# A change to a kernel

A Trainium2 kernel in raw Bass. Each change is traced through the code before it is run; then its result is given, and at the end why.

## The inputs

From the reference program:

~~~python
D_MODEL = 1024
BATCH = 1
SEQ = 1024
DEPTH = 2
N_A = DEPTH // 2
N_B = DEPTH - N_A
N_HEADS = 16
HEAD_DIM = D_MODEL // N_HEADS
CONV_WIDTH = 3
D_FF = ((8 * D_MODEL // 3 + 255) // 256) * 256
DILATED_GROUPS = ((128, 1), (512, 4), (2048, 16))
BLOCK = 128
EPS = 1e-6
kernel_name = "yoco_shortconv_dilated_alibi_trunk"
_drawn_inputs = setup_inputs
def setup_inputs(seed: int = 0) -> dict:
    key = jax.random.key(seed)
    ks = jax.random.split(key, 12)
    f32 = jnp.float32
    nrm = lambda k, shape, fan_in: jax.random.normal(k, shape, f32) * (fan_in ** -0.5)
    return {
        "x": jax.random.normal(ks[0], (BATCH, SEQ, D_MODEL), f32),
        "norm_g": 1.0 + 0.05 * jax.random.normal(ks[1], (DEPTH, 4, D_MODEL), f32),
        "conv_in_w": nrm(ks[2], (N_A, D_MODEL, 3 * D_MODEL), D_MODEL),
        "conv_w": nrm(ks[3], (N_A, CONV_WIDTH, D_MODEL), CONV_WIDTH),
        "conv_out_w": nrm(ks[4], (N_A, D_MODEL, D_MODEL), D_MODEL),
        "kv_norm_g": 1.0 + 0.05 * jax.random.normal(ks[5], (D_MODEL,), f32),
        "kv_w": nrm(ks[6], (D_MODEL, 2 * D_MODEL), D_MODEL),
        "q_w": nrm(ks[7], (N_B, D_MODEL, D_MODEL), D_MODEL),
        "o_w": nrm(ks[8], (N_B, D_MODEL, D_MODEL), D_MODEL),
        "ffn_in_w": nrm(ks[9], (DEPTH, D_MODEL, 2 * D_FF), D_MODEL),
        "ffn_out_w": nrm(ks[10], (DEPTH, D_FF, D_MODEL), D_FF),
    }
def setup_inputs(seed=0):
    import zlib
    import numpy as np
    out = dict(_drawn_inputs(seed))
    spreads = {}
    factors = {}
    for name, (base, spread) in spreads.items():
        noise = np.random.default_rng([zlib.crc32(name.encode()), seed]).standard_normal(out[name].shape)
        drawn = base * np.exp(spread * noise) if base else spread * noise
        out[name] = __import__('jax').numpy.asarray(drawn.astype(out[name].dtype))
    for name, factor in factors.items():
        out[name] = (out[name] * factor).astype(out[name].dtype)
    return out
~~~

## The kernel

This version passes the check below. Parts that the changes do not touch are left out, as marked.

~~~python
from contextlib import ExitStack
import numpy as np
import concourse.bass as bass
from concourse import mybir
F32 = mybir.dt.float32
F32R = mybir.dt.float32r
BF16 = mybir.dt.bfloat16
F16 = mybir.dt.float16
I32 = mybir.dt.int32
ALU = mybir.AluOpType
ACT = mybir.ActivationFunctionType
P = 128
HALF = 512
# ... lines 14 to 45 left out
        self.at = {pm: q for q, pm in enumerate(rounds)}
        self.last = {p: max(q for q, pm in enumerate(rounds) if pm[0] == p) for p in range(7)}
# ... lines 48 to 92 left out
        self.sem = sem
# ... lines 94 to 98 left out
    def at(self, phase, count):
        return self.sem, count + self.start[phase]
def trunk(nc, x, norm_g, conv_in_w, conv_w, conv_out_w, kv_norm_g, kv_w, q_w, o_w,
          ffn_in_w, ffn_out_w, out):
    _, SEQ, D = x.shape
# ... lines 104 to 107 left out
    HT = TT // 2
    HD = 64
    PAIRS = D // P
    STEPS = 2 * TT
    CHUNK = KT * P
    LEADS = 2 * 3 + HT
# ... lines 114 to 123 left out
    with ExitStack() as ctx:
        sem = lambda name: ctx.enter_context(nc.semaphore(name))
        keep = lambda name, shape, dt=F32: ctx.enter_context(nc.sbuf_tensor(name, [P, *shape], dt))
        ident = keep("ident", [P])
# ... lines 128 to 139 left out
        rden = keep("rden", [2])
# ... lines 141 to 144 left out
        def at(kb, name, shape, dt=F32):
            return nc.alloc_sbuf_tensor_at(name, [P, *shape], dt, offset=base + int(kb * KB))
# ... lines 147 to 150 left out
        x_lo = at(80, "x_lo", [KT, SEQ], F32R)
        y_hi = at(0, "y_hi", [KT, SEQ], F32R)
        y_lo_end = at(32, "y_lo_end", [KT // 2, SEQ], F32R)
# ... lines 154 to 165 left out
        y_lo_start = at(152, "y_lo_start", [KT // 2, SEQ], F32R)
# ... lines 167 to 179 left out
        u = at(204, "u", [SEQ + 2])
# ... lines 181 to 185 left out
        hid = at(204, "hid", [2, SEQ])
        hid_mix = [at(212 + 2 * i, f"hid_mix{i}", [HALF]) for i in range(2)]
        g_post = at(216, "g_post", [D])
        att = {"pt": at(8, "pt", [2, 2, SEQ], F32R),
               "v_split": [at((40, 168)[i], f"v_split{i}", [TT, 2, P], F32R) for i in range(2)],
               "k_stack": at(24, "k_stack", [2, 2, SEQ], F32R),
               "k_parts": at(152, "k_parts", [2, SEQ], F32R),
# ... lines 193 to 200 stand in the diff
        def w_split(n):
            if n < chunk0["attn"]:
# ... lines 203 to 219 left out
        psum = ctx.enter_context(nc.psum_tensor("banks", [P, 8, HALF], F32))
        bank = lambda b: psum[:, b, :]
        two_banks = lambda b: psum[:, b:b + 2, :].rearrange("p a c -> p (a c)")
# ... lines 223 to 234 left out
        spilled, stored = sem("spilled"), sem("stored")
        k_stacked = [sem(f"k_stacked{e}") for e in range(2)]
        q_stacked = [sem(f"q_stacked{e}") for e in range(2)]
        def signal(name, **per_phase):
            return Signal(sem(name), per_phase)
# ... lines 240 to 254 left out
        lead_turned = signal("lead_turned", attn=LEADS)
        v_turned = signal("v_turned", attn=2 * PAIRS)
# ... lines 257 to 263 stand in the diff
        mix_scaled = signal("mix_scaled", **with_left)
        down_hi = signal("down_hi", **of_down(2 * QN))
# ... lines 266 to 279 left out
        tc_hi_done = signal("tc_hi_done", norm1=3 * HT, norm3=3 * HT)
        lead_hi = signal("lead_hi", attn=LEADS)
        k_hi_done = signal("k_hi_done", attn=2 * PAIRS)
        q_hi_done = signal("q_hi_done", attn=2 * PAIRS)
        v_done = signal("v_done", attn=2 * PAIRS)
# ... lines 285 to 291 stand in the diff
        mix_first = signal("mix_first", conv_out=TT, oproj=TT)
        mix_done = signal("mix_done", conv_out=TT, oproj=TT, down0=TT, down1=TT)
# ... lines 294 to 323 left out
        lead_lo = signal("lead_lo", attn=LEADS)
        k_lo_done = signal("k_lo_done", attn=2 * PAIRS)
        q_lo_done = signal("q_lo_done", attn=2 * PAIRS)
# ... lines 327 to 335 stand in the diff
        c12_sum = signal("c12_sum", **of_down(HT))
        left_gained = signal("left_gained", **of_down(HT))
# ... lines 338 to 372 left out
        def place(s, last=False):
            if last and s >= 0:
                return 0, s // HT % 2, s % HT + HT * (s // TT)
            return s // STEPS, s % STEPS // TT, s % TT
        def apart(s, last):
# ... lines 378 to 419 left out
        def tile_finished(eng, ph, p, i):
            if i < HT - 1:
                eng.wait_ge(*down_tile.at(ph, (HT - 1) * plan.ends.index(p) + i + 1))
            else:
                eng.wait_ge(*down_done.at(ph, plan.last[p] + 1))
# ... lines 425 to 453 left out
        SCORE, PROB, OUT, TURN, PROJ = 0, 2, 4, 5, 6
# ... lines 455 to 465 left out
        def _(sp):
# ... lines 467 to 609 left out
            def stack_keys(r, e):
                moving, fixed = r
                sp.wait_ge(*k_lo_done.at("attn", moving * 2 + (2 * fixed + 2)))
# ... lines 613 to 617 left out
                for b in range(2):
                    sp.dma_start(att["k_stack"][b * HD:(b + 1) * HD, e].bitcast(F32),
                                 att["k_parts"][e * HD:(e + 1) * HD].bitcast(F32)).then_inc(k_stacked[e], 16)
            def stack_queries(r, h):
                moving, fixed = r
                cols = slice(h * HALF, (h + 1) * HALF)
                for e in range(2):
                    if e == 0:
                        sp.wait_ge(*q_lo_done.at("attn", moving * 2 + (2 * fixed + h + 1)))
# ... lines 627 to 636 left out
            def stack_first():
                for e in range(2):
                    sp.wait_ge(*k_lo_done.at("attn", 2))
                    for b in range(2):
                        sp.dma_start(att["k_stack"][b * HD:(b + 1) * HD, e].bitcast(F32),
                                     att["k_parts"][e * HD:(e + 1) * HD].bitcast(F32)).then_inc(k_stacked[e], 16)
                load_projection(5, 0)
                for h in range(2):
                    sp.wait_ge(*q_lo_done.at("attn", h + 1))
                    for e in range(2):
                        for b in range(2):
                            sp.dma_start(att["q_stack"][b * HD:(b + 1) * HD, e,
                                                        h * HALF:(h + 1) * HALF].bitcast(F32),
                                         att["q_parts"][e * HD:(e + 1) * HD, b].bitcast(F32)) \
# ... lines 651 to 678 left out
                sp.dma_start(out[0, t * P:(t + 1) * P, :], resid[:, t, :]).then_inc(stored, 16)
            sp.wait_ge(stored, 16 * TT)
# ... lines 681 to 687 stand in the diff
                passes = [(w, a, k) for w, a in ((0, x_hi), (0, x_lo), (1, x_hi))
                          for k in range(KT)]
                for i, (w, a, k) in enumerate(passes):
                    mm = pe.matmul(bank(out_bank), w_of[:, w, k * P:(k + 1) * P],
                                   a[:, k, h * HALF:(h + 1) * HALF],
                                   start=(i == 0), stop=(i == len(passes) - 1))
                    if i == len(passes) - 1:
                        mm.then_inc((chunk_done if h else half_done).sem, 1)
# ... lines 696 to 721 left out
            def turn_tile(ph, t, src):
# ... lines 723 to 726 left out
                for k in range(KT):
                    mm = pe.transpose(psum[:, b + k // 4, (k % 4) * P:(k % 4 + 1) * P],
                                      src[:, k, :], ident[:])
                mm.then_inc(xt_turned.sem, 1)
# ... lines 731 to 748 left out
            def turn_output(t):
                if t == HT:
                    pe.wait_ge(*o_done.at("attn", STEPS * (PAIRS - 1) + STEPS - HT + 1))
                    pe.wait_ge(*mix_first.at("oproj", HT - 1 + 1))
                else:
                    pe.wait_ge(*o_done.at("attn", STEPS * PAIRS))
# ... lines 755 to 757 left out
                for k in range(KT):
                    mm = pe.transpose(psum[:, b + k // 4, (k % 4) * P:(k % 4 + 1) * P],
                                      by_tile(resid[:, t, :])[:, k, :], ident[:])
                mm.then_inc(xt_turned.sem, 1)
            def turn_lead(j):
                t0, q, many = lead(j)
                if many == 1:
                    pe.wait_ge(*o_done.at("attn", STEPS * (PAIRS - 1) + HT + t0 + 1))
                pe.wait_ge(*lead_lo.at("attn", j))
                for t in range(many):
                    for k in range(2):
                        mm = pe.transpose(lead_banks(j)[:, t, k, :],
                                          by_tile(resid[:, t0 + t, :])[:, 2 * q + k, :], ident[:])
                mm.then_inc(lead_turned.sem, 1)
            token_rows = {"conv_out": (lambda k: y_hi[:, k], y_lo_rows),
                          "oproj": (lambda k: x_hi[:, k], lambda k: x_lo[:, k])}
            def tile_chunk(ph, norm_ph, c, t):
                half, q = c % KT // HT, c % HT
                last = q == HT - 1
# ... lines 777 to 784 left out
                elif q == 0 and ph == "oproj" and half:
                    pe.wait_ge(*(max_done if t < 2 else pl_done).at("attn", STEPS * PAIRS))
                elif ph == "oproj" and not half and t < HT:
                    pe.wait_ge(*lead_lo.at("attn", 7 + t if last else 3 * (t // 2) + q + 1))
                    if q == 0 and t < 2:
                        pe.wait_ge(*q_lo_done.at("attn", 2 * PAIRS - 1 + t))
# ... lines 791 to 794 left out
                for i, (a, w, k) in enumerate(passes):
                    mm = pe.matmul(bank(token_bank(ph, half, t)), a(2 * q + k)[:, t * P:(t + 1) * P],
# ... lines 797 to 799 left out
                if t % HT == HT - 1:
                    mm.then_inc(chunk_done.sem, 1)
                elif last:
                    mm.then_inc(tok_done.sem, 1)
# ... lines 804 to 839 left out
            def up_product(ph, norm_ph, n, p):
# ... lines 841 to 858 left out
                for i, (a, b, q) in enumerate(passes):
                    mm = pe.matmul(bank(b_out), up_split[:, p, a, q * P:(q + 1) * P],
                                   block(RIGHT_OF[p], b)[:, q, :],
                                   start=(i == 0), stop=(i == len(passes) - 1))
                mm.then_inc(up_done.sem, 1)
# ... lines 864 to 869 left out
            def down_layer(ph, norm_ph, turning):
                up = ph.replace("down", "up")
                NP = plan.pairs
# ... lines 873 to 889 left out
                def tile_product(q, i):
                    p, m = plan.product(q)
                    b_out = down_bank(p in (M5, M4, M7, M2), i)
                    first, last = (m == NP - 1, m == 0) if p == M6 else (m == 0, m == NP - 1)
# ... lines 894 to 897 left out
                    for j, (a, b) in enumerate(passes):
                        mm = pe.matmul(bank(b_out), side[:, a, 0, i * P:(i + 1) * P], side[:, b, 1, :],
                                       start=(p in (M3, M5, M1, M2) and first and j == 0),
                                       stop=(last and j == len(passes) - 1), skip_group_check=True)
                    if i == HT - 1 and q < QN - 2:
                        mm.then_inc(down_done.sem, 1)
                    elif i == HT - 1 and q == QN - 1:
                        mm.then_inc(down_done.sem, 2)
                    elif i < HT - 1 and last:
                        mm.then_inc(down_tile.sem, 1)
# ... lines 908 to 920 left out
            def project(r, i):
# ... lines 922 to 925 left out
                if i == 0:
# ... lines 927 to 929 left out
                    if pos == 0:
                        pe.wait_ge(*q_lo_done.at("attn", done - 1))
                    elif pos == 1:
                        pe.wait_ge(*q_lo_done.at("attn", done))
                    elif pos in (2, 4):
                        pe.wait_ge(*k_lo_done.at("attn", done + pos // 2))
                    else:
                        pe.wait_ge(*vv_lo.at("attn", done + pos // 2))
                n, k = i // KT, i % KT
                w, a = ((0, x_hi), (0, x_lo), (1, x_hi))[n]
                mm = pe.matmul(bank(PROJ + pos % 2), w_split(chunk0["attn"] + c)[:, w, k * P:(k + 1) * P],
                               a[:, k, h * HALF:(h + 1) * HALF],
                               start=(i == 0), stop=(i == PER_HALF - 1))
                if i == PER_HALF - 1:
                    mm.then_inc((chunk_done if h else half_done).sem, 1)
            def turn_values(r, h, b=PROJ + 1):
                moving, fixed = r
                before = moving * 2 + (2 * fixed + h)
                pe.wait_ge(*v_done.at("attn", before + 1))
                pe.wait_ge(*vv_lo.at("attn", before))
                for j in range(4):
                    mm = pe.transpose(psum[:, b, j * P:(j + 1) * P],
                                      att["v_t"][:, j * P:(j + 1) * P], ident[:])
                mm.then_inc(v_turned.sem, 1)
            def attend(a, s0, s1, filled, last=False):
                moving, fixed = a
                steps = moving * STEPS + fixed * STEPS
                def scores(s):
                    over, e, i = place(s, last)
                    pair = fixed + over
                    n_keys = (i + 1) * P
                    pe.wait_ge(*max_done.at("attn", steps + s - apart(s, last)))
                    if i % 4 == 0:
                        halves = moving * 2 + (2 * pair + 1 + i // 4)
                        pe.wait_ge(q_stacked[e], halves * 32)
                    if i == 0:
                        pe.wait_ge(k_stacked[e], moving * 32 + (pair + 1) * 32)
                    b = SCORE + apart(s, last)
                    for lo in range(0, n_keys, HALF):
                        hi = min(lo + HALF, n_keys)
                        for n in range(2):
                            mm = pe.matmul(psum[:, b + lo // HALF, 0:hi - lo],
                                           att["q_stack"][:, e, i * P:(i + 1) * P],
                                           att["k_stack"][:, e, n, lo:hi],
                                           start=(n == 0), stop=(n == 1))
                    mm.then_inc(s_done.sem, 1)
                def turn_probs(s):
                    _, _, i = place(s, last)
                    pe.wait_ge(*exp_done.at("attn", steps + (s + 1)))
                    b = PROB
                    pe.wait_ge(*pl_done.at("attn", steps + s))
                    if last and s == TT:
                        pe.wait_ge(*lead_lo.at("attn", 6))
                    for j in range(i + 1):
                        mm = pe.transpose(psum[:, b + j // 4, (j % 4) * P:(j % 4 + 1) * P],
                                          att["scores"][:, s % 2, j * P:(j + 1) * P], ident[:])
                    mm.then_inc(p_turned.sem, 1)
                def outputs(s):
                    over, e, i = place(s, last)
# ... lines 989 to 1007 stand in the diff
                        tile_chunk("oproj", "norm3", c, t)
# ... lines 1009 to 1015 stand in the diff
                        turn_probs(s)
                        if s < LEADS:
# ... lines 1018 to 1029 stand in the diff
                    turn_output(HT + 1)
                    return
                for s in range(s0, s1):
# ... lines 1033 to 1035 left out
                    def fill(r0, r1):
                        for i in range(first + r0 * RUN, first + r1 * RUN):
                            project(nxt, i)
# ... lines 1039 to 1046 stand in the diff
                    fill(min(third, runs), min(2 * third, runs))
                    if s in TURNED_AT:
                        turn_values(nxt, TURNED_AT[s])
                    fill(min(2 * third, runs), runs)
            def project_first(pos, i):
                part, h = OPENING[pos]
                if i == 0:
                    if h == 0:
                        pe.wait_ge(*lo_ready.at("attn", part + 1))
                    if pos == 2:
                        pe.wait_ge(*xl_ready.at("norm2", TT))
                        pe.wait_ge(*k_lo_done.at("attn", 1))
                    elif pos == 3:
                        pe.wait_ge(*v_done.at("attn", 1))
                    elif pos == 4:
                        pe.wait_ge(*k_lo_done.at("attn", 2))
                    elif pos == 5:
                        pe.wait_ge(*q_lo_done.at("attn", 1))
                n, k = i // KT, i % KT
                w, a = ((0, x_hi), (0, x_lo), (1, x_hi))[n]
                mm = pe.matmul(bank(PROJ + pos % 2),
# ... lines 1068 to 1070 left out
                if i == PER_HALF - 1:
                    mm.then_inc((chunk_done if h else half_done).sem, 1)
            pe.wait_ge(*xl_ready.at("norm2", TT // 2))
            for i in range(6 * PER_HALF):
                if i in TURNS:
                    turn("norm2", TURNS[i])
                if i in (3 * PER_HALF + KT, 5 * PER_HALF + KT):
                    turn_values((0, 0), i // PER_HALF // 2 - 1, TURN)
# ... lines 1079 to 1081 left out
            for n in range(2):
                mm = pe.matmul(psum[:, SCORE, 0:P], att["q_stack"][:, 0, 0:P],
                               att["k_stack"][:, 0, n, 0:P], start=(n == 0), stop=(n == 1))
            mm.then_inc(s_done.sem, 1)
            attend((0, 0), 0, 2, STEPS)
            pe.wait_ge(*vv_lo.at("attn", 2))
# ... lines 1088 to 1094 left out
            down_layer("down1", "norm4", False)
        @program.scalar
        def _(act):
# ... lines 1098 to 1104 stand in the diff
                    return
                s = n % RAW_RING
                if chunk0["attn"] <= n < chunk0["oproj"] + 2:
                    act.wait_ge(w_scaled.sem, moving + (n - chunk0["attn"] + 1
                                                        + w_scaled.start["attn"]))
# ... lines 1110 to 1120 left out
                elif n == chunk0["oproj"] + KT - 1:
                    act.wait_ge(*pv_done.at("attn", STEPS * PAIRS))
# ... lines 1123 to 1126 left out
                act.copy(w_split(n)[:, 0, :], raw(n)).then_inc(hi_ready.sem, 1)
# ... lines 1128 to 1132 left out
            def high_part(ph, t):
                act.wait_ge(*xt_turned.at(ph, t + 1))
                act.copy(tile_of(x_hi, t), by_tile(two_banks(turn_bank(ph, t)))) \
                    .then_inc(xh_ready.sem, 1)
            def lead_high(j):
                act.wait_ge(*lead_turned.at("attn", j + 1))
                act.copy(lead_rows(x_hi, j), lead_banks(j)).then_inc(lead_hi.sem, 1)
            def output_high(t):
                act.wait_ge(*xt_turned.at("oturn", t - HT + 1))
                act.copy(tile_of(x_hi, t), by_tile(two_banks(turn_bank("oturn", t)))) \
# ... lines 1143 to 1149 left out
            def t3_high(ph, t):
                act.wait_ge(*t3_done.at(ph, t + 1))
                act.copy(in_block(T3_X, 0, t), in_rows(t3, t)).then_inc(t3_hi_done.sem, 1)
            def xr_high(ph, t):
                act.wait_ge(*xt_turned.at(ph, t + 1))
                act.copy(in_rows(xr, t), half_bank(turn_bank(ph, t))).then_inc(xr_done.sem, 1)
            def b22_high(ph, t):
                act.wait_ge(*xt_turned.at(ph, t + 1))
                act.copy(in_block(B22_X, 0, t), half_bank(turn_bank(ph, t) + 1)).then_inc(xh_ready.sem, 1)
# ... lines 1159 to 1163 left out
            def sums_high(ph, t, i):
# ... lines 1165 to 1167 left out
                act.copy(in_block(m, 0, t), src).then_inc(tc_hi_done.sem, 1)
# ... lines 1169 to 1174 left out
            def up_high(ph, k):
# ... lines 1176 to 1191 left out
                act.copy(up_split[:, p, 0, :], src).then_inc(up_hi.sem, 1)
# ... lines 1193 to 1320 left out
            def up_layer(ph, norm_ph, down):
# ... lines 1322 to 1324 left out
                for k in range(PRODUCTS * FT):
# ... lines 1326 to 1330 left out
                    if p == 1:
                        act.wait_ge(*up_done.at(ph, k + 1))
                        act.wait_ge(*hid1_done.at(ph, n))
                        act.copy(first_up[:], bank(up_bank(k))).then_inc(s1_done.sem, 1)
# ... lines 1335 to 1342 left out
            def down_layer(ph, norm_ph):
                pre = norm_ph == "norm2"
                def take_m3(i):
                    tile_finished(act, ph, M3, i)
                    act.copy(acc_half(HT + i, 1), bank(down_bank(False, i))).then_inc(m3_taken.sem, 1)
# ... lines 1348 to 1351 left out
                def take_m1(i):
# ... lines 1353 to 1355 left out
                    act.copy(acc_half(i, 0), bank(down_bank(False, i))).then_inc(m1_taken.sem, 1)
# ... lines 1357 to 1410 left out
            act.dma_start(x_spill.rearrange("t p d -> p t d"), resid[:]).then_inc(spilled, 16)
            def project(r, pos, order=ORDER):
# ... lines 1413 to 1418 left out
                if part == 0:
# ... lines 1420 to 1422 left out
                    act.copy(att["k_parts"][:, 0, cols], bank(b)) \
                        .then_inc(k_hi_done.sem, 1)
                elif part == 1:
                    act.wait_ge(*v_turned.at("attn", moving * 2 + (2 * fixed + h)))
                    act.copy(att["v_t"][:], bank(b)).then_inc(v_done.sem, 1)
                else:
# ... lines 1429 to 1431 left out
                    act.activation(att["q_parts"][:, 0], bank(b), ACT.Copy,
                                   scale=-float(HD) ** -0.5).then_inc(q_hi_done.sem, 1)
            def values_high(r, h, b=PROJ + 1):
                moving, fixed = r
                act.wait_ge(*v_turned.at("attn", moving * 2 + (2 * fixed + h + 1)))
                act.copy(att["v_split"][fixed % 2][:, 4 * h:4 * h + 4, :, 0:HD],
                         bank(b).rearrange("p (j e d) -> p j e d", e=2, d=HD)) \
                    .then_inc(vv_hi.sem, 1)
            def attend(a, s0, s1, filled, last=False):
                moving, fixed = a
                steps = moving * STEPS + fixed * STEPS
                chunk = lambda pair, c: prepare(chunk0["attn"] + 3 * (pair + 1) + 2 + c,
                                                moving if isinstance(moving, int) else moving * 3)
                def probs_high(s):
                    n = (place(s, last)[2] + 1) * P
                    act.wait_ge(*p_turned.at("attn", steps + (s + 1)))
# ... lines 1448 to 1470 stand in the diff
                        if s + 1 < STEPS:
                            exponentials(steps, s + 1, last)
                        if s == HT + 1:
                            act.dma_start(g_post[:, HALF:], row(norm_g[1, 1, HALF:])).then_inc(post_in, 16)
                        if LEADS - HT <= s < LEADS:
                            x_again(s - (LEADS - HT))
                        if s in TILE_TAKEN_AT:
                            if s == TT - 1:
                                for e in range(2):
                                    act.wait_ge(q_stacked[e], 64 * PAIRS)
# ... lines 1481 to 1489 stand in the diff
                    for t in range(HT, TT):
                        output_high(t)
                        x_again(t)
                    return
                for s in range(s0, s1):
# ... lines 1495 to 1505 stand in the diff
                    if s in TAKEN_AT:
                        project((moving, fixed + 1), TAKEN_AT.index(s))
            def exponentials(steps, s, last=False):
                n = (place(s, last)[2] + 1) * P
                act.wait_ge(*max_done.at("attn", steps + (s + 1)))
                act.wait_ge(*rden_done.at("attn", steps + (s - 1)))
                act.activation(att["scores"][:, s % 2, 0:n], att["scores"][:, s % 2, 0:n],
                               ACT.Exp, bias=neg_max[:, s % 2:s % 2 + 1], scale=-1.0,
                               accum_out=den[:, s % 2:s % 2 + 1]).then_inc(exp_done.sem, 1)
# ... lines 1515 to 1520 left out
            values_high((0, 0), 0, TURN)
            project((0, 0), 3, OPENING)
            project((0, 0), 4, OPENING)
            prepare(chunk0["attn"] + 4)
            values_high((0, 0), 1, TURN)
            project((0, 0), 5, OPENING)
            exponentials(0, 0)
            attend((0, 0), 0, 2, STEPS)
            act.wait_ge(spilled, 16)
            with act.Fori(0, PAIRS // 2 - 1) as g:
                for pp in range(2):
                    attend((g * 2, pp), 2, STEPS + 2, STEPS + 2)
            attend((0, PAIRS - 2), 2, STEPS, STEPS)
            attend((0, PAIRS - 1), 0, STEPS, 0, True)
# ... lines 1535 to 1538 left out
        def _(dve):
            grant(dve, lo_ready, u_done, tap_done, ymul_done, yl_done, mix_first, mix_done, x_new_right,
                  up_lo, u2_done, u3_done, c22_done, c21_done, c12_done, c11_done,
# ... lines 1542 to 1549 stand in the diff
                    return
                dve.wait_ge(hi_ready.sem, moving + (n + 1 + CREDIT))
                dve.tensor_tensor(w_split(n)[:, 1, :], raw(n), f32(w_split(n)[:, 0, :]), ALU.subtract) \
# ... lines 1553 to 1562 left out
            def lead_low(j):
                dve.wait_ge(*lead_hi.at("attn", j + 1))
                dve.tensor_tensor(lead_rows(x_lo, j), lead_banks(j), f32(lead_rows(x_hi, j)),
                                  ALU.subtract).then_inc(lead_lo.sem, 1)
# ... lines 1567 to 1617 left out
            def right_added(ph, t):
# ... lines 1619 to 1621 left out
                dve.scalar_tensor_tensor(out=x_tile, in0=right(mixed(ph, t)),
                                         scalar=rstd1[:, t:t + 1], in1=x_tile,
                                         op0=ALU.mult, op1=ALU.add).then_inc(x_new_right.sem, 1)
            def whole_added(ph, t):
# ... lines 1626 to 1631 left out
                dve.scalar_tensor_tensor(out=by_tile(resid[:, t, :]), in0=mixed(ph, t),
                                         scalar=rstd1[:, t:t + 1], in1=by_tile(resid[:, t, :]),
                                         op0=ALU.mult, op1=ALU.add).then_inc(x_new_right.sem, 1)
# ... lines 1635 to 1966 left out
            dist, neg_log, bias = att["dist"][:], att["neg_log"][:], att["bias"][:]
# ... lines 1968 to 2001 left out
            def project(r, pos, order=ORDER):
# ... lines 2003 to 2007 left out
                if part == 0:
                    dve.wait_ge(*k_hi_done.at("attn", count))
                    dve.tensor_tensor(att["k_parts"][:, 1, cols], bank(b),
                                      f32(att["k_parts"][:, 0, cols]), ALU.subtract) \
                       .then_inc(k_lo_done.sem, 1)
                elif part == 2:
                    dve.wait_ge(*q_hi_done.at("attn", count))
                    dve.scalar_tensor_tensor(out=att["q_parts"][:, 1], in0=bank(b),
# ... lines 2016 to 2018 left out
                       .then_inc(q_lo_done.sem, 1)
            def values_low(r, h, b=PROJ + 1):
                moving, fixed = r
                dve.wait_ge(*vv_hi.at("attn", moving * 2 + (2 * fixed + h + 1)))
                v = att["v_split"][fixed % 2][:, 4 * h:4 * h + 4]
                dve.tensor_tensor(v[:, :, :, HD:P],
                                  bank(b).rearrange("p (j e d) -> p j e d", e=2, d=HD),
                                  f32(v[:, :, :, 0:HD]), ALU.subtract).then_inc(vv_lo.sem, 1)
            def head_bias(moving, fixed, e, part):
                cols = slice((1 - part) * HALF, (2 - part) * HALF)
                dve.wait_ge(*slope_ready.at("attn", moving + (fixed + 1)))
                dve.scalar_tensor_tensor(out=bias[:, cols], in0=dist[:, cols], scalar=slope[:, e:e + 1],
                                         in1=neg_log[:, cols], op0=ALU.mult, op1=ALU.add) \
# ... lines 2032 to 2036 left out
            def last_bias(e, part, count):
                cols = slice((1 - part) * HALF, (2 - part) * HALF)
                dve.scalar_tensor_tensor(out=bias[:, cols], in0=dist[:, cols], scalar=slope[:, e:e + 1],
                                         in1=neg_log[:, cols], op0=ALU.mult, op1=ALU.add) \
                   .then_inc(bias_ready.sem, 1)
                dve.wait_ge(*bias_ready.at("attn", 4 * PAIRS - 2 + count))
            def negated_scores(steps, s, last=False):
                n = (place(s, last)[2] + 1) * P
                dve.wait_ge(*s_done.at("attn", steps + (s + 1)))
                dve.wait_ge(*p_turned.at("attn", steps + (s - 1)))
                dve.sem_inc(held, 1)
                dve.tensor_tensor_reduce(
                    out=att["scores"][:, s % 2, 0:n], in0=psum_row(SCORE + apart(s, last), n),
                    in1=att["bias"][:, SEQ - n:SEQ], scale=1.0, scalar=3e38,
                    op0=ALU.add, op1=ALU.min,
                    accum_out=neg_max[:, s % 2:s % 2 + 1]).then_inc(max_done.sem, 1)
            def attend(a, s0, s1, filled, last=False):
                moving, fixed = a
                steps = moving * STEPS + fixed * STEPS
                chunk = lambda pair, c: prepare(chunk0["attn"] + 3 * (pair + 1) + 2 + c,
                                                moving if isinstance(moving, int) else moving * 3)
                def probs_low(s):
                    n = (place(s, last)[2] + 1) * P
                    dve.wait_ge(*ph_done.at("attn", steps + (s + 1)))
                    dve.tensor_tensor(att["pt"][:, s % 2, 1, 0:n],
                                      psum_row(PROB, n),
                                      f32(att["pt"][:, s % 2, 0, 0:n]), ALU.subtract) \
                       .then_inc(pl_done.sem, 1)
                def invert(s):
                    dve.wait_ge(*exp_done.at("attn", steps + (s + 1)))
# ... lines 2067 to 2083 stand in the diff
                    project((0, fixed), 5)
                    biases = 0
                    for s in range(STEPS):
                        if s + 1 in (HT, TT, TT + HT):
                            dve.wait_ge(*max_done.at("attn", steps + (s + 1)))
                            for part in range(1 if s + 1 == HT else 2):
                                biases += 1
# ... lines 2091 to 2111 stand in the diff
                        output_low(t)
                    return
                for s in range(s0, s1):
# ... lines 2115 to 2117 left out
                    other_head = s + 1 in (TT, STEPS)
                    if other_head:
                        dve.wait_ge(*max_done.at("attn", steps + (s + 1)))
# ... lines 2121 to 2130 stand in the diff
                    if s < filled and s % STEPS in CHUNK_AT:
                        chunk(fixed + s // STEPS, CHUNK_AT[s % STEPS])
                    if s in TAKEN_AT:
# ... lines 2134 to 2142 left out
            values_low((0, 0), 0, TURN)
# ... lines 2144 to 2148 left out
            values_low((0, 0), 1, TURN)
# ... lines 2150 to 2164 left out
        def _(pool):
# ... lines 2166 to 2177 left out
            def inverse_root(sums, means, out_, t, before, mean_sig, rstd_sig, ph):
                pool.wait_ge(*before.at(ph, t + 1))
                pool.tensor_scalar(means[:, t:t + 1], sums[:, t:t + 1], 1.0 / D, EPS,
                                   ALU.mult, ALU.add).then_inc(mean_sig.sem, 1)
# ... lines 2182 to 2186 left out
            def first_mean(ph, t):
                pool.wait_ge(*sq0_done.at(ph, t + 1))
                pool.tensor_scalar(mean0[:, t:t + 1], square0[:, t:t + 1], 1.0 / D, EPS,
                                   ALU.mult, ALU.add).then_inc(mean0_done.sem, 1)
# ... lines 2191 to 2193 left out
            def first_root(ph, t):
                pool.wait_ge(*sq1_done.at(ph, t + 1))
                pool.wait_ge(*mean0_done.at(AFTER[ph], t + 1))
                pool.tensor_scalar(mean1[:, t:t + 1], square1[:, t:t + 1], 1.0 / D,
                                   mean0[:, t:t + 1], ALU.mult, ALU.add).then_inc(mean1_done.sem, 1)
# ... lines 2199 to 2243 left out
            def left_added(ph, t):
                pool.wait_ge(*mix_scaled.at(ph, t + 1))
                x_tile = left(by_tile(resid[:, t, :]))
                pool.tensor_tensor(x_tile, x_tile, left(mixed(ph, t)), ALU.add).then_inc(x_new.sem, 1)
            def sums_low(ph, t, i):
                m, src = ((T1_X, in_rows(xr, t)), (T2_X, in_rows(t3, t)), (T4_X, t4_tile[:]))[i]
                pool.wait_ge(*tc_hi_done.at(ph, 3 * (t - HT) + i + 1))
                pool.tensor_tensor(in_block(m, 1, t), src, in_block(m, 0, t).bitcast(F32),
                                   ALU.subtract).then_inc(tc_lo_done.sem, 1)
            def down_layer(ph, norm_ph):
# ... lines 2254 to 2259 left out
                def gain_left(i):
                    t = HT + i
                    pool.wait_ge(*sq0_done.at(ph, i + 1))
                    pool.tensor_scalar(mean0[:, t:t + 1], square0[:, t:t + 1], 1.0 / D, EPS,
                                       ALU.mult, ALU.add).then_inc(mean0_done.sem, 1)
                    pool.tensor_tensor(acc_half(t, 0), acc_half(t, 0), g_post[:, 0:HALF], ALU.mult) \
                        .then_inc(left_gained.sem, 1)
                def whole_root(i):
# ... lines 2268 to 2270 left out
                    pool.tensor_scalar(mean1[:, t:t + 1], square1[:, t:t + 1], 1.0 / D,
                                       mean0[:, t:t + 1], ALU.mult, ALU.add).then_inc(mean1_done.sem, 1)
# ... lines 2273 to 2376 left out
~~~

## The check

Each version is built for the chip and then run in the instruction-level simulator with its race detector on. The run must end, and the outputs must be finite and agree with the reference within bounds. A version can fail by a data race, a semaphore race, a deadlock, NaN or inf, wrong values, a read of memory that it has not written, or a refusal by the build. The simulator fills memory that was never written with NaN and refuses most reads of bytes that still belong to an earlier tile.

## Change 1, to the kernel above

~~~diff
--- before.py
+++ after.py
@@ -193,8 +193,7 @@
                "q_stack": at(144, "q_stack", [2, SEQ], F32R),
                "q_parts": at(192, "q_parts", [2, HALF], F32R), "scores": at(196, "scores", [2, SEQ]),
                "neg_log": at(204, "neg_log", [SEQ]), "bias": at(208, "bias", [SEQ]),
-               "dist": at(212, "dist", [SEQ], F16), "v_t": at(214, "v_t", [HALF]),
-               "o_second": at(216, "o_second", [P]), "o_sum": at(216.5, "o_sum", [P])}
+               "dist": at(212, "dist", [SEQ], F16), "v_t": at(214, "v_t", [HALF])}
         dist_i = at(8, "dist_i", [SEQ], I32)
         def raw(n):
             return (raw_first if n < chunk0["attn"] else raw_second)[:, n % RAW_RING, :]
@@ -257,7 +256,6 @@
         s_done = signal("s_done", attn=STEPS * PAIRS)
         p_turned = signal("p_turned", attn=STEPS * PAIRS)
         pv_done = signal("pv_done", attn=STEPS * PAIRS)
-        o_turned = signal("o_turned", attn=STEPS * PAIRS)
         hi_ready = signal("hi_ready", **chunks)
         c_done = signal("c_done", conv_in=2 * KT)
         yh_done = signal("yh_done", conv_in=2 * KT)
@@ -285,7 +283,6 @@
         vv_hi = signal("vv_hi", attn=2 * PAIRS)
         exp_done = signal("exp_done", attn=STEPS * PAIRS)
         ph_done = signal("ph_done", attn=STEPS * PAIRS)
-        second_done = signal("second_done", attn=STEPS * PAIRS)
         o_scaled = signal("o_scaled", attn=STEPS * PAIRS)
         lo_ready = signal("lo_ready", **chunks)
         u_done = signal("u_done", conv_in=2 * KT)
@@ -327,9 +324,8 @@
         vv_lo = signal("vv_lo", attn=2 * PAIRS)
         max_done = signal("max_done", attn=STEPS * PAIRS)
         pl_done = signal("pl_done", attn=STEPS * PAIRS)
-        sum_done = signal("sum_done", attn=STEPS * PAIRS)
+        o_done = signal("o_done", attn=STEPS * PAIRS)
         rden_done = signal("rden_done", attn=STEPS * PAIRS)
-        o_done = signal("o_done", attn=STEPS * PAIRS)
         setup_step = signal("setup_step", norm0=3)
         gain_step = signal("gain_step", norm2=4)
         dist_ready = signal("dist_ready", attn=1)
@@ -681,7 +677,7 @@
         @program.tensor
         def _(pe):
             grant(pe, lead_turned, half_done, chunk_done, tok_done, down_done, down_tile, up_done, xt_turned, v_turned, s_done, p_turned,
-                  pv_done, o_turned)
+                  pv_done)
             def weights(n, ph, moving=0):
                 pe.wait_ge(*lo_ready.at(ph, moving + n))
             def half_product(w_of, out_bank, h, hook=None):
@@ -989,19 +985,13 @@
                     pair = fixed + over
                     pe.wait_ge(*pl_done.at("attn", steps + (s + 1)))
                     pe.wait_ge(*vv_lo.at("attn", moving * 2 + (2 * pair + 1 + i // 4)))
-                    pe.wait_ge(*sum_done.at("attn", steps + s))
+                    pe.wait_ge(*o_done.at("attn", steps + s))
                     for j in range(i + 1):
-                        mm = pe.matmul(psum[:, OUT, 0:2 * P].rearrange("p (n q) -> p n q", n=2),
-                                       att["v_split"][pair % 2][:, j, e, :],
-                                       att["pt"][:, s % 2, :, j * P:(j + 1) * P],
-                                       start=(j == 0), stop=(j == i))
+                        for n in range(2):
+                            mm = pe.matmul(psum[:, OUT, 0:P], att["pt"][:, s % 2, n, j * P:(j + 1) * P],
+                                           att["v_split"][pair % 2][:, j, e, :],
+                                           start=(j == 0 and n == 0), stop=(j == i and n == 1))
                     mm.then_inc(pv_done.sem, 1)
-                def turn_part(s):
-                    pe.wait_ge(*sum_done.at("attn", steps + (s + 1)))
-                    pe.wait_ge(*o_done.at("attn", steps + s))
-                    if last and s + 1 in range(LEADS - HT, LEADS):
-                        pe.wait_ge(*lead_lo.at("attn", s + 2))
-                    pe.transpose(psum[:, TURN, 0:P], att["o_sum"][:], ident[:]).then_inc(o_turned.sem, 1)
                 if last:
                     def unit(c, t):
                         weights(c + 1, "oproj")
@@ -1009,7 +999,6 @@
                     for s in range(STEPS):
                         if s + 1 < STEPS:
                             scores(s + 1)
-                        turn_part(s - 2)
                         if s in UNITS_WITHIN:
                             unit(*UNITS_WITHIN[s])
                         outputs(s - 1)
@@ -1018,12 +1007,10 @@
                             turn_lead(s)
                         if 1 <= s <= len(UNITS):
                             unit(*UNITS[s - 1])
-                    turn_part(STEPS - 2)
                     unit(HT, 2)
                     outputs(STEPS - 1)
                     unit(HT, 3)
                     unit(HT + 1, 1)
-                    turn_part(STEPS - 1)
                     turn_output(HT)
                     unit(HT + 1, 2)
                     unit(HT + 1, 3)
@@ -1039,8 +1026,6 @@
                     third = (runs + 2) // 3
                     fill(0, min(third, runs))
                     scores(s + 1)
-                    if s >= 2:
-                        turn_part(s - 2)
                     turn_probs(s)
                     if s >= 1:
                         outputs(s - 1)
@@ -1098,7 +1083,7 @@
             grant(act, hi_ready, c_done, yh_done, sq0_done, mix_scaled, sq1_done, sq2_done, xh_ready,
                   up_hi, s1_done, silu1_done, silu2_done, down_hi, m3_taken, m5_taken, m1_taken,
                   xn_first, xr_done, t3_hi_done,
-                  tc_hi_done, lead_hi, k_hi_done, q_hi_done, v_done, vv_hi, exp_done, ph_done, second_done,
+                  tc_hi_done, lead_hi, k_hi_done, q_hi_done, v_done, vv_hi, exp_done, ph_done,
                   o_scaled)
             def prepare(n, moving=0):
                 if n >= CHUNKS:
@@ -1448,23 +1433,18 @@
                     act.wait_ge(*pv_done.at("attn", steps + (s - 1)))
                     act.copy(att["pt"][:, s % 2, 0, 0:n], psum_row(PROB, n)) \
                         .then_inc(ph_done.sem, 1)
-                def second_part(s):
+                def scaled(s):
                     act.wait_ge(*pv_done.at("attn", steps + (s + 1)))
-                    act.wait_ge(*sum_done.at("attn", steps + s))
-                    act.copy(att["o_second"][:], psum[:, OUT, P:2 * P]).then_inc(second_done.sem, 1)
-                def divide(s):
-                    act.wait_ge(*o_turned.at("attn", steps + (s + 1)))
                     act.wait_ge(*rden_done.at("attn", steps + (s + 1)))
                     over, e, i = place(s, last)
                     pair = fixed + over
                     act.activation(resid[:, i, bass.ds(moving * P + (pair * P + e * HD), HD)],
-                                   psum[:, TURN, HD:P], ACT.Copy, scale=rden[:, s % 2:s % 2 + 1]) \
+                                   psum[:, OUT, HD:P], ACT.Copy, scale=rden[:, s % 2:s % 2 + 1]) \
                         .then_inc(o_scaled.sem, 1)
                 if last:
                     project((0, fixed), 5)
                     for s in range(STEPS):
-                        divide(s - 2)
-                        second_part(s - 1)
+                        scaled(s - 1)
                         probs_high(s)
                         if s < LEADS:
                             lead_high(s)
@@ -1481,9 +1461,7 @@
                             first_square("oproj", TILE_TAKEN_AT[s])
                         if s in LAST_CHUNK_AT:
                             prepare(chunk0["oproj"] + LAST_CHUNK_AT[s])
-                    divide(STEPS - 2)
-                    second_part(STEPS - 1)
-                    divide(STEPS - 1)
+                    scaled(STEPS - 1)
                     prepare(chunk0["oproj"] + KT - 1)
                     act.dma_start(g_post[:, 0:HALF], row(norm_g[1, 1, 0:HALF])).then_inc(post_in, 16)
                     act.dma_start(g_pre[:], row(norm_g[1, 2])).then_inc(pre_in, 16)
@@ -1495,11 +1473,9 @@
                     nxt = (moving, fixed + 1 + s // STEPS)
                     if s in SPLIT_AT:
                         values_high(nxt, SPLIT_AT[s])
-                    if s >= 2:
-                        divide(s - 2)
                     probs_high(s)
                     if s >= 1:
-                        second_part(s - 1)
+                        scaled(s - 1)
                     exponentials(steps, s + 1)
                     if s < filled and s % STEPS in CHUNK_AT:
                         chunk(fixed + s // STEPS, CHUNK_AT[s % STEPS])
@@ -1542,8 +1518,8 @@
                   v_sum_done, hid1_done, hid2_done, mix_made,
                   down_lo, dve_sum, m4_added, c11_sum, c21_sum, c22_part, c22_sum, t3_done, t3_lo_done, tc_done, xn_ready,
                   xl_ready, table_step, bias_ready, slope_ready,
-                  lead_lo, k_lo_done, q_lo_done, vv_lo, max_done, pl_done, sum_done,
-                  rden_done, o_done)
+                  lead_lo, k_lo_done, q_lo_done, vv_lo, max_done, pl_done, o_done,
+                  rden_done)
             f32 = lambda a: a.bitcast(F32)
             def prepare(n, moving=0):
                 if n >= CHUNKS:
@@ -2067,17 +2043,12 @@
                     dve.wait_ge(*o_done.at("attn", steps + (s - 1)))
                     dve.reciprocal(rden[:, s % 2:s % 2 + 1], den[:, s % 2:s % 2 + 1]) \
                        .then_inc(rden_done.sem, 1)
-                def sum_parts(s):
-                    dve.wait_ge(*second_done.at("attn", steps + (s + 1)))
-                    dve.wait_ge(*o_turned.at("attn", steps + s))
-                    dve.tensor_tensor(att["o_sum"][:], psum[:, OUT, 0:P], att["o_second"][:],
-                                      ALU.add).then_inc(sum_done.sem, 1)
                 def halves_added(s):
                     dve.wait_ge(*o_scaled.at("attn", steps + (s + 1)))
                     over, e, i = place(s, last)
                     pair = fixed + over
                     o_tile = resid[:, i, bass.ds(moving * P + (pair * P + e * HD), HD)]
-                    dve.scalar_tensor_tensor(out=o_tile, in0=psum[:, TURN, 0:HD],
+                    dve.scalar_tensor_tensor(out=o_tile, in0=psum[:, OUT, 0:HD],
                                              scalar=rden[:, s % 2:s % 2 + 1], in1=o_tile,
                                              op0=ALU.mult, op1=ALU.add).then_inc(o_done.sem, 1)
                 if last:
@@ -2091,21 +2062,18 @@
                                 last_bias(place(s + 1, last)[1], part, biases)
                         if s + 1 < STEPS:
                             negated_scores(steps, s + 1, last)
-                        halves_added(s - 2)
                         if s - 1 in LAST_CHUNK_AT:
                             prepare(chunk0["oproj"] + LAST_CHUNK_AT[s - 1])
                         if s - 1 in TILE_TAKEN_AT:
                             if s == TT:
                                 dve.wait_ge(post_in, 16 * 3)
                             take_output("oproj", 0, TILE_TAKEN_AT[s - 1])
-                        sum_parts(s - 1)
+                        halves_added(s - 1)
                         probs_low(s)
                         if s < LEADS:
                             lead_low(s)
                         invert(s)
-                    halves_added(STEPS - 2)
                     prepare(chunk0["oproj"] + HT + 2)
-                    sum_parts(STEPS - 1)
                     halves_added(STEPS - 1)
                     prepare(chunk0["oproj"] + KT - 1)
                     for t in range(HT, TT):
@@ -2121,10 +2089,8 @@
                         head_bias(moving, fixed + (s + 1) // STEPS, (s + 1) // TT % 2, 0)
                     negated_scores(steps, s + 1)
                     probs_low(s)
-                    if s >= 2:
-                        halves_added(s - 2)
                     if s >= 1:
-                        sum_parts(s - 1)
+                        halves_added(s - 1)
                     invert(s)
                     if other_head:
                         head_bias(moving, fixed + (s + 1) // STEPS, (s + 1) // TT % 2, 1)
~~~

### Trace

1. Hunks in the diff's order:
   - `att`: `o_second` and `o_sum` (216 to 217 KiB) go.
   - Signals: `o_turned`, `second_done` and `sum_done` go; `o_done` moves up.
   - PE `grant`: loses `o_turned`.
   - PE `outputs`: operands swap, out is `psum[:, OUT, 0:P]`, wait becomes `o_done` at `steps + s`; `turn_part` goes.
   - PE last branch, its tail and the steady loop: `turn_part` calls go.
   - ACT `grant`: loses `second_done`.
   - ACT: `second_part` and `divide` become `scaled`, reading `psum[:, OUT, HD:P]` and writing `resid`; calls are `scaled(s - 1)`, from `s >= 1` in the steady loop where `divide` began at `s >= 2`.
   - DVE `grant`: loses `sum_done`.
   - DVE: `sum_parts` goes; `halves_added` reads OUT and is called with `s - 1`.

2. The product. Before, stationary `v_split[:, j, e, :]` with moving `pt` gave [value columns, part, query]; the parts were added and transposed to [query, value column]. Now stationary `pt[:, s % 2, n, ...]` is [128 keys, 128 queries] and moving `v_split[:, j, e, :]` is [128 keys, 128 columns], so `lhsT.T @ rhs` gives [query, 64 high + 64 low] directly. Accumulating over n = 0, 1 does the old `o_sum` addition. The group starts at `j == 0 and n == 0` and stops at `j == i and n == 1`; 128 fp32 columns are 512 B of one bank. Both operands are F32R in SBUF. The values and legality hold.

3. Reuse of the OUT bank. `outputs(s)` waits for `o_done` at `steps + s`, so `halves_added(s - 1)` has completed; that one waited for `o_scaled` at `steps + (s - 1) + 1`, so `scaled(s - 1)` has read OUT too. ACT and DVE reads of OUT are ordered by `o_scaled`, so they do not meet in the bank. PE, ACT and DVE are chained here.

4. `rden` and `den`. `invert(s)` rewrites `rden[s % 2]`, last read by `scaled(s - 2)` and `halves_added(s - 2)`; its printed wait on `o_done` at `steps + (s - 1)` covers both. `scaled(0)` needs `rden_done` 1, from `invert(0)` in DVE trip 0. `exponentials` keeps its wait on `rden_done` before rewriting `den`.

5. Could the new order deadlock? Trip s = 1: PE runs scores(2), turn_probs(1) (needs exp_done 2, from ACT trip 0), outputs(0) (needs pl_done 1 from DVE trip 0, o_done 0). ACT runs probs_high(1), scaled(0) (pv_done 1, rden_done 1), exponentials(2). DVE runs negated_scores(2), probs_low(1), halves_added(0) (o_scaled 1), invert(1). Every wait points to an earlier trip or to an instruction ahead in the same trip. A middle trip is the same pattern shifted. At the start of the last pair s = 0 takes `scaled(-1)`: `place(-1, last)` gives over -1, the final step of the preceding pair, following `scaled(14)` at s = 15 there. The tail runs outputs(15), scaled(15), halves_added(15): 16 per pair, matching `STEPS * PAIRS`. No cycle appears.

6. Waits that left with `turn_part`: `sum_done`, `o_done` and, in the last pair, `lead_lo` at `s + 2`. The last guarded TURN against leads; attention no longer writes TURN. `turn_lead(j)` still waits for `lead_lo` j, and for `many == 1` for `o_done`. For the two-tile leads, `outputs(-1)` at s = 0 waits for all but the last step of the preceding pairs, which is as strong as before. `turn_output(HT)` previously followed `turn_part(STEPS - 1)` and now has only `o_done` 13 of the pair plus `mix_first` 4; its bank line is left out, although the `mix_first` wait suggests the banks of the output-projection tiles. `turn_output(HT + 1)` waits for all of `o_done`, covering OUT.

7. The moved write to `resid`. `scaled` writes `resid[:, i, ...]`, and its first call moved from trip 2 to trip 1. Who else holds `resid` at that time? On ACT: `act.dma_start(x_spill.rearrange("t p d -> p t d"), resid[:]).then_inc(spilled, 16)`. This DMA reads all of `resid`. In the printed ACT sequence afterwards come `exponentials(0, 0)`, `attend((0, 0), 0, 2, STEPS)`, then `act.wait_ge(spilled, 16)`, then the `Fori` whose attends start at s = 2.

8. Run by hand. Old: `attend((0, 0), 0, 2, STEPS)` has s = 0 and 1, and `if s >= 2: divide(s - 2)` never fires, so the first write of `resid` by ACT was `divide(0)` at s = 2, after the spilled wait; `second_part(0)` at s = 1 wrote only `o_second`. New: at s = 1, `if s >= 1: scaled(s - 1)` calls `scaled(0)`, with over 0, e 0, i 0, pair 0. It writes `resid[:, 0, 0:64]` ahead of `act.wait_ge(spilled, 16)`. DVE then runs `halves_added(0)` on the same tile at its s = 1.

9. Does some other wait order the DMA's read before it? `scaled(0)` waits for `pv_done` 1 and `rden_done` 1. Those lead through `outputs(0)`, `pl_done`, `vv_lo`, `exp_done`, `max_done`, the stacked keys and queries, and `k_lo_done` and `q_lo_done`; none of the printed lines waits for `spilled`. Issuing the DMA earlier from ACT is no order: the Trainium skill states that the ordering an author has for a DMA is its completion semaphore at the full 16. The transfer is 8 tiles of 128 x 1024 fp32, 4 MiB. Lines 1515 to 1520 and parts of the SP code are left out; the printed wait's place, exactly ahead of the former first write, indicates that it was the guard. The question stays open into a fault: a read of `resid` by the DMA and a write by ACT are unordered.

10. Ranking. The unordered pair at `resid[:, 0, 0:64]` is met in the second attention step, on every schedule as a missing order. Corrupted `x_spill` values would follow only if the timing overlaps. The unseen bank of `turn_output(HT)` comes much later and probably holds. The forecast is a data race between the spill DMA and `scaled(0)`.

Verdict before the run: it fails with a data race (chance of passing: 6 in 100).

### Result

The version failed with a data race.

~~~text
RaceCondition: Single-core race (core 0)
WRITE(resid_65) without proper synchronization with prior op READ(resid_65) that updates spilled to 16, but this WRITE only waited on spilled >= 0. The prior op is SDMA packets on HWDGE queue of Activation (qActDynamicHW) engines 0,1,2,3,4,5,6,7,8,9,10,11,12,13,14,15 (#3 on engine 0).
Prior Instruction I-13718 : ACT DMACopy out=[dt.float32@x_spill_set:[[1024, 128], [131072, 8], [1, 1024]]] in=[dt.float32@resid_65_set:[[8192, 128], [1024, 8], [1, 1024]]] queue=qActDynamicHW mode=Copy oob_is_err=True cce_op=AluOpType.bypass single_packet=False ant_dge_precooked=True  update:S[spilled]+=16
Current Instruction I-13765 : ACT Activation wait:S[rden_done]>=17 out=[dt.float32@resid_65_set:[[8192, 128], [1, 64]]] in=[dt.float32@banks_set+2112:[[4096, 128], [1, 64]], 0, dt.float32@rden_set:[[2, 128], [1, 1]], 0] func=ActivationFunctionType.Copy  update:S[o_scaled]++1
~~~

## Trying a fix

Steps 7 to 9 found this fault: I-13718 is the `x_spill` DMA reading `resid` and raising `spilled` to 16; I-13765 is `scaled(0)`, whose own printed wait is `rden_done` 17. Its `spilled >= 0` shows that `act.wait_ge(spilled, 16)` comes too late.

~~~diff
--- before.py
+++ after.py
@@ -1502,6 +1502,6 @@
             project((0, 0), 5, OPENING)
             exponentials(0, 0)
+            act.wait_ge(spilled, 16)
             attend((0, 0), 0, 2, STEPS)
-            act.wait_ge(spilled, 16)
             with act.Fori(0, PAIRS // 2 - 1) as g:
                 for pp in range(2):
~~~

ACT now waits for the full 16 before `scaled(0)`, and `halves_added(0)` follows through `o_scaled`. The DMA is already issued on ACT ahead of the wait, so no cycle arises, and no count or space changes. Later writes keep their order. The remaining risk is a hidden second fault: `turn_output(HT)` lost a preceding `turn_part`, and its bank is not printed. Its `mix_first` wait makes a projection bank likely, so the patch probably passes. Chance of passing: 88 in 100.

The patched version passed the check.

The run confirms that the early wait ends the race and shows no second fault or deadlock; the patched version was not run on a chip. It cures the fault and keeps the whole change. It gives up the overlap of the spill with ACT's trip 0, which writes no `resid`; splitting the `attend` so that the wait stands between trips 0 and 1 would keep it. The forecast's projection bank for `turn_output(HT)` rests on left-out lines.

## Why change 1 failed

The rule comes from the message: here, a compute write to `resid` by ACT or DVE must be ordered after the spill's read by a wait for the full count of `spilled`, its own or one that it follows through other waits. Before the change, `divide` began at `if s >= 2`, so `attend((0, 0), 0, 2, STEPS)` wrote no `resid`, and the wait after it stood before the first write.

A chip would be exposed too. The Trainium skill's DMA page says that only the full completion count means that all data has landed, and issuing the DMA earlier on ACT is no completion. Where the overlap occurs, `x_spill` can take attention output in place of the residual (not run).

The trace in hindsight. The forecast before the first run was right. Steps 7 to 9 decided it.

Step 6 says "attention no longer writes TURN". That is too broad: `turn_values((0, 0), i // PER_HALF // 2 - 1, TURN)` still writes that bank in the opening, and the banks that `turn_lead` writes are not printed. The conclusion does not depend on it.

Step 6 is also wrong that `turn_output(HT)` has only `o_done` 13 and `mix_first` 4: on PE it follows `outputs(STEPS - 1)`, which already waits for `o_done` at `steps + STEPS - 1`, the 15th of the pair, as `turn_part(STEPS - 1)` did. Step 6's doubt over `turn_output(HT)`, whose bank line is left out, is settled for the simulator: the patched version keeps those waits and passes. Step 9 left open whether an unseen line waits for `spilled`; "only waited on spilled >= 0" closes that. The deadlock check of step 5 also stands in the patched version.

To carry over. When a software pipeline is shortened so that a stage runs one trip earlier, check each wait placed between a peeled prologue and its loop: the stage's first write may now fall before a wait that guarded it, here against a DMA still reading that buffer.
